# A change to a kernel

A Trainium2 kernel in raw Bass. Each change is traced through the code before it is run; then its result is given, and at the end why.

## The inputs

From the reference program:

~~~python
D_MODEL = 1024
BATCH = 1
SEQ = 256
DEPTH = 1
SSD_HEADS = 16
SSD_HEAD_DIM = 64
SSD_INNER = SSD_HEADS * SSD_HEAD_DIM
SSD_GROUPS = 2
SSD_STATE = 128
SSD_CONV = 4
SSD_CHUNK = 128
CONV_CH = SSD_INNER + 2 * SSD_GROUPS * SSD_STATE
SB_HEADS = 8
SB_HEAD_DIM = 64
SB_INNER = SB_HEADS * SB_HEAD_DIM
SB_BLOCK = 128
N_BRANCH = 2
MEM_LEN = 256
XA_HEADS = 4
XA_HEAD_DIM = 128
XA_INNER = XA_HEADS * XA_HEAD_DIM
N_EXPERTS = 32
TOP_K = 4
D_FF = D_MODEL
SWIGLU_LIMIT = 7.0
SWIGLU_ALPHA = 1.702
MOE_BLOCK = 256
EPS = 1e-6
SPLIT_Z = SSD_INNER
SPLIT_XBC = SPLIT_Z + CONV_CH
SPLIT_DT = SPLIT_XBC + SSD_HEADS
SPLIT_Q = SPLIT_DT + SB_INNER
SPLIT_K = SPLIT_Q + SB_INNER
SPLIT_V = SPLIT_K + SB_INNER
N_IN = SPLIT_V + N_BRANCH * D_MODEL
kernel_name = "hybrid_ssd_stickbreak_moe_block"
~~~

The reference program's inputs, by name, type and shape:

~~~text
x: float32 [1, 256, 1024]
mem: float32 [1, 256, 1024]
g_mix: float32 [1, 1024]
w_in: float32 [1, 1024, 6160]
conv_w: float32 [1, 4, 1536]
conv_b: float32 [1, 1536]
dt_bias: float32 [1, 16]
a_log: float32 [1, 16]
d_skip: float32 [1, 16]
g_ssd: float32 [1, 1024]
w_ssd_out: float32 [1, 1024, 1024]
w_sb_out: float32 [1, 512, 1024]
w_out: float32 [1, 1024, 1024]
g_xattn: float32 [1, 1024]
g_mem: float32 [1, 1024]
w_xq: float32 [1, 1024, 512]
w_xkv: float32 [1, 1024, 1024]
w_xo: float32 [1, 512, 1024]
g_moe: float32 [1, 1024]
w_router: float32 [1, 1024, 32]
b_router: float32 [1, 32]
w_gu: float32 [1, 32, 1024, 2048]
b_gu: float32 [1, 32, 2048]
w_down: float32 [1, 32, 1024, 1024]
b_down: float32 [1, 32, 1024]
g_final: float32 [1024]
~~~

## The kernel

This version passes the check below. Parts that the changes do not touch are left out, as marked.

~~~python
from contextlib import ExitStack
import numpy as np
import concourse.bass as bass
from concourse import mybir
F32 = mybir.dt.float32
F32R = mybir.dt.float32r
BF16 = mybir.dt.bfloat16
U32 = mybir.dt.uint32
I32 = mybir.dt.int32
ALU = mybir.AluOpType
ACT = mybir.ActivationFunctionType
AX = mybir.AxisListType
P = 128
D = 1024
T = 256
TB = T // P
KD = D // P
# ... lines 18 to 20 left out
NCB = (D + 2 * GRP * NST) // P
# ... lines 22 to 24 left out
NE, TOPK, FF = 32, 4, 1024
LIM, ALPHA = 7.0, 1.702
COL_Z, COL_XBC = 0, D
# ... lines 28 to 34 left out
SW = 512
SLOTS = 64
GE = 4
# ... lines 38 to 42 left out
PAIRS = 10
OLD_PAIRS = 8
GU_PR = KD // 2
EXP_PR = GU_PR + FF // P // 4
def stripes():
    s = [("xbc", "w_in", COL_XBC + SW * i, KD, "channel", "act") for i in range(3)]
    s += [("q", "w_in", COL_Q, KD, "channel", "dve"), ("k", "w_in", COL_K, KD, "channel", "dve"),
          ("v", "w_in", COL_V, KD, "token", "act")]
    s += [("z", "w_in", COL_Z + SW * i, KD, "token", "act") for i in range(2)]
    s += [("gate", "w_in", COL_G + SW * i, KD, "token", "act") for i in range(4)]
    for i in range(2):
        s += [("ssd_out", "w_ssd_out", SW * i, KD, "token", "dve"),
              ("sb_out", "w_sb_out", SW * i, SB_IN // P, "token", "dve")]
    s += [("xk", "w_xkv", 0, KD, "channel", "act")]
    s += [("out", "w_out", SW * i, KD, "token", "dve") for i in range(2)]
    s += [("xv", "w_xkv", H_XA * DX, KD, "token", "act")]
    s += [("xq", "w_xq", 0, KD, "channel", "act")]
    s += [("xo", "w_xo", SW * i, H_XA * DX // P, "token", "dve") for i in range(2)]
# ... lines 61 to 65 left out
CHUNKS = [(n, c) for n, st in enumerate(STRIPES) for c in range(st[3] // 4)]
# ... lines 67 to 69 left out
FRONT_CH = len(CHUNKS)
# ... lines 71 to 74 left out
    before = EMPTIED[:EMPTIED.index(n) + 1]
# ... lines 76 to 82 left out
LAST_RAW = FRONT_CH - RING_SPLIT
# ... lines 84 to 89 left out
def lo_tile(m, k):
    if m == 0:
        return ("dve", k + 1) if k < LO_HALF else ("pool", k - LO_HALF + 1)
    if m < LO_DVE:
        return "dve", KT * m - LO_HALF + k + 1
    return "pool", LO_HALF + KT * (m - LO_DVE) + k + 1
def lo_counts(m):
    return dict(lo_tile(m, k) for k in range(KT))
def lo_count(m):
    return lo_tile(m, KT - 1)
def hi_count(m, k):
    return k + 1 if m == 0 else KT + m
def halves_pair(m):
    return (HALF_SLOT + 2 * (m % SPLIT)) // 2
QUADS = 5
RING_QUADS = RING // 4
KV_QUAD, SPARE_QUAD = RING_QUADS, RING_QUADS + 1
QUAD_ORDER = [KV_QUAD, 0, 1, 2, SPARE_QUAD]
STEP_PR = BODY * EXP_PR
assert (LAST_RAW % RING_SPLIT, RING_SPLIT, X_SLOT) == (2, 5, 5)
assert STEP_PR % OLD_PAIRS == 0
assert PAIRS == 2 * QUADS and halves_pair(FRONT_CH - 3) == 3 and halves_pair(FRONT_CH - 1) == 5
DN_PR = EXP_PR - GU_PR
MAIN_PR = NE * EXP_PR
def gu_at(n, c):
    return c if n == 0 else n * EXP_PR - DN_PR + c
def dn_at(n, c):
    return (n + 1) * EXP_PR - DN_PR + GU_PR + c if n < NE - 1 else MAIN_PR - DN_PR + c
ONCE = PAIRS
# ... lines 119 to 125 stand in the diff
SHIFTED = 2 * HALVED
LAST_WHOLE = MAIN_PR // 2 - 11
def home(m):
    return (m - (ONCE < m < SHIFTED)) % PAIRS
def whole(quad):
    return HALVED <= quad <= LAST_WHOLE
def pair_sem(m):
    return home(m) - home(m) % 2 if whole(m // 2) else home(m)
def pair_filled(m):
    if m == ONCE:
        return 16
    return 16 * sum(i != ONCE and pair_sem(i) == pair_sem(m) and not (whole(i // 2) and i % 2)
                    for i in range(m + 1 if not whole(m // 2) else m - m % 2 + 1))
def last_user(m):
    return max(i for i in range(m - m % 2 if whole(m // 2) else m)
               if i != ONCE and (home(i) == home(m) or whole(m // 2) and home(i) // 2 == home(m) // 2))
TR_X, TR_Y, TR_MEM, TR_MERGED, TR_H1, TR_H2 = range(6)
NORMED = [0, 2, 4]
WARM = (14, 4)
XLO = {TR_MERGED: (2, 4)}
K_BANK = (5, 7, 4, 6)
H2_BANKS = (4, 5)
SQUARED = {"x": 1, "y": 5, "mem": 7, "h1": 8, "h2a": 9, "h2b": 10, "final0": 11, "final1": 12}
ROW_MIX, ROW_XATTN, ROW_MEM, ROW_SSD = 0, KD, 2 * KD, 3 * KD
ROW_CW = 4 * KD
ROW_CB = ROW_CW + CONV * NCB
ROW_FIN = ROW_CB + NCB
ROWS = ROW_FIN + KD
def build(nc, x_rows, columns, mem_rows, chunks, w_step, dt_bias, a_log, d_skip, g_moe, w_router, b_router,
          w_gu, b_gu, w_down, b_down, out):
    ctx = ExitStack()
    with ctx:
        def sb(name, shape, dt=F32):
            return ctx.enter_context(nc.sbuf_tensor(name, shape, dt))
# ... lines 160 to 167 left out
        h = sb("h", [P, TB, D])
# ... lines 169 to 184 left out
        aligned_of["xs"] = aligned()
        xs = sb("xs", [P, TB, D])
# ... lines 187 to 191 left out
        gates = sb("gates", [P, TB, 2 * D])
        xn_at = aligned()
        xn = sb("xn", [P, TB, D])
        kv_quad = nc.alloc_sbuf_tensor_at("kv_quad", [P, 4, CH], F32, offset=kv_at)
        aligned_of["scr"] = aligned()
        scr = sb("scr", [P, 4, 512])
        aligned_of["junk"] = aligned()
        junk_t = sb("junk", [P, 2 * TB * TABW])
        pcol = sb("pcol", [P, ROWS])
        ident = sb("ident", [P, P])
        ones = sb("ones", [P, P])
        u_strict = sb("u_strict", [P, P])
        front_tri = sb("front_tri", [P, 4, P])
        nones, u_incl, l_strict, nl_incl = (front_tri[:, i, :] for i in range(4))
        identx = sb("identx", [P, TABW])
        iota_s = sb("iota_s", [P, SLOTS])
        iota_e = sb("iota_e", [P, NE])
        wr = sb("wr", [P, KD, NE])
        gmoe = sb("gmoe", [P, KD])
        head_rows = sb("head_rows", [P, 3, H_SSD])
        brt = sb("brt", [P, NE])
        ss = sb("ss", [P, 16])
        mhalf = sb("mhalf", [P, 4])
        eps = sb("eps", [P, 1])
        lg = sb("lg", [P, TB, NE])
        top8 = sb("top8", [P, TB, 8])
        idx8 = sb("idx8", [P, TB, 8], U32)
        idxf = sb("idxf", [P, TB, TOPK])
        g4 = sb("g4", [P, TB, TOPK])
        rsm = sb("rsm", [P, 8])
        xas = sb("xas", [P, 3, 2 * H_XA])
        mask = sb("mask", [P, TB, NE], BF16)
# ... lines 224 to 230 stand in the diff
        w_dt_hi, w_dt_lo = (nc.alloc_sbuf_tensor_at(f"w_dt_{part}", [P, KD, H_SSD], F32R,
                                                    offset=aligned_of["qT"] + i * KD * H_SSD * 4)
                            for i, part in enumerate(("hi", "lo")))
        mem_lo = nc.alloc_sbuf_tensor_at("mem_lo", [P, KD, T], F32R, offset=aligned_of["xs"])
        mem_hi = nc.alloc_sbuf_tensor_at("mem_hi", [P, KD, T], F32R, offset=kv_at)
        sb_hi = nc.alloc_sbuf_tensor_at("sb_hi", [P, SB_IN // P, T], F32R, offset=aligned_of["qT"])
        sb_lo = nc.alloc_sbuf_tensor_at("sb_lo", [P, SB_IN // P, T], F32R, offset=aligned_of["scr"])
        o_hi, o_lo = (nc.alloc_sbuf_tensor_at(f"o_{name}", [P, H_XA, T], F32R,
                                              offset=aligned_of["scr"] + i * H_XA * T * 4)
                      for i, name in enumerate(("hi", "lo")))
        kT = kv[:, 0:D].rearrange("p (c t) -> p c t", t=T)
        v = kv[:, D:].rearrange("p (b d) -> p b d", b=TB)
        scr2 = small[:, 0:1024].rearrange("p (a b) -> p a b", a=2)
        cbm = small[:, 1024:1536].rearrange("p (c l) -> p c l", l=P)
        btok = small[:, 1536:1792].rearrange("p (g n) -> p g n", g=GRP)
        dt4 = small[:, 1792:2048].rearrange("p (a b h) -> p a b h", a=8, b=TB)
        junk = junk_t[:].bitcast(BF16)
        z = xbuf[:, 0:TB * D].rearrange("p (b d) -> p b d", b=TB)
        xw = xbuf[:, TB * D:TB * D + D]
        merged = z
        xdt = xn
        memx = xn
        xkT = xn[:, 0, :].rearrange("p (c t) -> p c t", t=T)
        xv = xn[:, 1, :].rearrange("p (b d) -> p b d", b=TB)
        dfac_hi, dfac_lo = (nc.alloc_sbuf_tensor_at(f"dfac_{part}", [P, 2, 512], F32R,
                                                    offset=gates_at + i * 2 * 512 * 4)
                            for i, part in enumerate(("hi", "lo")))
        da_hi = nc.alloc_sbuf_tensor_at("da_hi", [P, TB, H_SSD], F32R, offset=small_at + 1792 * 4)
        strict_r = nc.alloc_sbuf_tensor_at("strict_r", [P, P], F32R, offset=gates_at + 4 * 512 * 4)
        x_scale = nc.alloc_sbuf_tensor_at("x_scale", [P, T], F32, offset=gates_at + 3 * 2 * 512 * 4)
        efac = scr[:, 2:4, :]
        s0 = scr[:, 0:2, :]
        dtT = scr[0:H_SSD, 2, 0:T]
        gfac = scr2
        SBC = 3 * P
        xcf = xcT[:].rearrange("p c t -> p (c t)")
        sp = [xcf[:, 768 * i:768 * (i + 1)].rearrange("p (a b) -> p a b", a=2) for i in range(2)]
        wsb = [xcf[:, 768 * (2 + i):768 * (3 + i)].rearrange("p (a b) -> p a b", a=2) for i in range(2)]
        xqT = kT
        hn2 = xn
        prob = xbuf[:, 0:TB * D].rearrange("p (u m) -> p u m", m=T)
        probT = small[:].rearrange("p (h m t) -> p h m t", h=H_XA, m=TB)
        rankx, gatex = (junk_t[:, i * TB * TABW:(i + 1) * TB * TABW].rearrange("p (b e) -> p b e", b=TB)
                        for i in range(2))
        bgu = front_tri[:].rearrange("p a b -> p (a b)")
        hn_hi = nc.alloc_sbuf_tensor_at("hn_hi", [P, TB, D], F32R, offset=h_at)
        hn_lo = nc.alloc_sbuf_tensor_at("hn_lo", [P, TB, D], F32R, offset=xn_at)
# ... lines 278 to 284 stand in the diff
        gl = xbuf[:, 0:512]
        ul = xbuf[:, 512:1024]
        sg = xbuf[:, 1024:1536]
        actv = xbuf[:, 1536:2048]
        actT = xbuf[:, 2048:2560].rearrange("p (c s) -> p c s", c=8)
        yb = xbuf[:, 2560:3072]
        nT_flat = nT[:].rearrange("p k t -> p (k t)")
        actT_last = nT_flat[:, 0:512].rearrange("p (c s) -> p c s", c=8)
        hotT_last = nT_flat[:, 512:768].rearrange("p (b t) -> p b t", b=TB)
        onehot = scr[:, 0, :].rearrange("p (b e s) -> p b e s", b=TB, e=GE)
        onehot_r = nc.alloc_sbuf_tensor_at("onehot_r", [P, TB, GE, SLOTS], F32R, offset=aligned_of["scr"])
        gatehot = scr[:, 1:3, :].rearrange("p b (e u s) -> p b e u s", e=GE, u=2)
        oh4 = scr[:, 2, 0:TB * TOPK * NE].rearrange("p (b j e) -> p b j e", b=TB, j=TOPK)
        ohg = xbuf[:, 2048:2048 + TB * TOPK * NE].rearrange("p (b j e) -> p b j e", b=TB, j=TOPK)
        hotT = scr[:, 3, 2 * P:4 * P].rearrange("p (b t) -> p b t", b=TB)
        sel = scr[:, 3, 0:GE * SLOTS].rearrange("p (e s) -> p e s", e=GE)
        def pair_rows(t):
            return t[:].rearrange("p b (c q k) -> p b c k q", q=P, k=4)
        def paired(t):
            return t[:].rearrange("p b (c k q) -> p b c k q", k=4, q=P)
        def ring_slot(m):
            return ring[:, slot(m), :]
        def quad_home(q):
            r = QUAD_ORDER[q]
            return {KV_QUAD: kv_quad, SPARE_QUAD: spare_quad}[r][:, :, :] if r >= RING_QUADS else \
                ring[:, 4 * r:4 * r + 4, :]
        def pair_home(q):
            return quad_home(q // 2)[:, 2 * (q % 2):2 * (q % 2) + 2, :]
        def main_pair(m):
            return once[:, :, :] if m == ONCE else pair_home(home(m))
        def main_full(m):
            return once_in if m == ONCE else pair_full[pair_sem(m)]
        def quadrant(i):
            return slice(NE * i, NE * i + NE)
        ps = ctx.enter_context(nc.psum_tensor("ps", [P, 8, 512], F32))
        x_in, prm_in, dtw_in, mem_in, late_in, moe_in = map(
            sem, ("x_in", "prm_in", "dtw_in", "mem_in", "late_in", "moe_in"))
# ... lines 322 to 325 left out
        chunk_used = sem("chunk_used")
# ... lines 327 to 356 left out
        rt_done, rt_max, rt_exp, rt_mask, rk_done, rk_ready, gt_out = map(
            sem, ("rt_done", "rt_max", "rt_exp", "rt_mask", "rk_done", "rk_ready", "gt_out"))
# ... lines 359 to 372 left out
        def low_part(eng, ops, name, m, tiles=range(KT)):
            eng.wait_ge(slot_full[slot(m)], filled(m))
            for k in tiles:
                eng.wait_ge(hi_ready, hi_count(m, k))
                c = slice(k * SW, (k + 1) * SW)
# ... lines 378 to 383 left out
        def _(sp_):
# ... lines 385 to 403 left out
            def first_free(q):
                r, late = QUAD_ORDER[q // 2], q % 2
                if r == 0:
                    eng, count = lo_count(LAST_RAW + 1 if late else FRONT_CH - 1)
                    sp_.wait_ge(lo_ready[eng], count)
                elif r == 1 and not late:
                    eng, count = lo_count(LAST_RAW + 2)
                    sp_.wait_ge(lo_ready[eng], count)
                    sp_.wait_ge(chunk_used, products_done(FIRST["xq"]))
                elif r == KV_QUAD and not late:
                    sp_.wait_ge(xa_lg, H_XA)
                    sp_.wait_ge(chunk_used, products_done(FIRST["xv"]))
# ... lines 416 to 418 left out
                elif r != SPARE_QUAD:
                    sp_.wait_ge(chunk_used, next(m for m in range(FRONT_CH - SPLIT, FRONT_CH)
# ... lines 421 to 423 left out
            for m, (n, c) in enumerate(CHUNKS):
# ... lines 425 to 427 left out
                if m == 0:
                    half = LO_HALF * SW
# ... lines 430 to 439 left out
                if m == RING_SPLIT + 1:
                    sp_.dma_start(wr[:].rearrange("p (c k) n -> p c k n", k=4),
# ... lines 442 to 449 left out
                if m == CHUNK_AT[(FIRST["xk"], 0)]:
                    fetch_down(main_pair(dn_at(0, 0)), 0, 0, main_full(dn_at(0, 0)))
                if m == CHUNK_AT[(FIRST["xk"], 1)]:
                    sp_.wait_ge(sb_o, 4)
                    for i in range(4):
                        sp_.dma_start(bgu[quadrant(i), :], b_gu[0, :, i * SW:(i + 1) * SW]).then_inc(moe_in, 16)
                if m == CHUNK_AT[(FIRST["xv"], 0)]:
                    sp_.wait_ge(chunk_used, products_done(FIRST["sb_out"] + 2))
                    fetch_down(main_pair(dn_at(0, 1)), 0, 1, main_full(dn_at(0, 1)))
                if m == CHUNK_AT[(FIRST["xq"], 0)]:
                    first_free(1)
                    fetch_gate_up(main_pair(1), 0, 1, main_full(1))
            def pair_free(m):
                if m < dn_at(0, 0):
                    first_free(home(m))
                elif m == ONCE:
                    sp_.wait_ge(seeded, TB)
                    sp_.wait_ge(tr_done, 4 * TR_H2 + 4)
                    sp_.wait_ge(rt_done, TB)
                else:
                    sp_.wait_ge(chunk_used, FRONT_CH + last_user(m) + 1)
            for n, c in EARLY:
                m = gu_at(n, c)
                pair_free(m)
                fetch_gate_up(main_pair(m), n, c, main_full(m))
            for n in range(2, NE + 1):
                for c in range(GU_PR):
                    if n < NE:
                        m = gu_at(n, c)
# ... lines 479 to 492 stand in the diff
                        if not whole(m // 2):
                            pair_free(m)
                            fetch_down(main_pair(m), n - 1, c, main_full(m),
                                       tail_full if m == MAIN_PR - 1 else None)
                        elif c == 0:
                            pair_free(m)
                            fetch_down_quad(m, n - 1)
            def overflow_pairs(it, g):
                for j in range(BODY):
                    for c in range(EXP_PR):
                        m = j * EXP_PR + c
                        sp_.wait_ge(chunk_used, it * STEP_PR + (FRONT_CH + MAIN_PR + m - OLD_PAIRS + 1))
                        w, full = pair_home(m % OLD_PAIRS), over_full[m % OLD_PAIRS]
                        if c < GU_PR:
                            fetch_gate_up(w, g * BODY + j, c, full)
                        else:
                            fetch_down(w, g * BODY + j, c - GU_PR, full)
            with sp_.If(overflow_cond(sp_)):
                sp_.wait_ge(chunk_used, FRONT_CH + MAIN_PR)
                with sp_.Fori(0, NPASS - 1) as p_:
                    with sp_.Fori(0, NIT) as g:
                        overflow_pairs(p_ * NIT + g, g)
            for b in range(TB):
                sp_.wait_ge(out_ready, b + 1)
                sp_.dma_start(out[0, b * P:(b + 1) * P, :], xn[:, b, :]).then_inc(out_sem, 16)
            sp_.wait_ge(out_sem, 16 * TB)
        @block.gpsimd
        def _(pool):
            def root(name, c0, cols, width, dve_sums=0):
# ... lines 522 to 524 left out
                s = ss[:, c0:c0 + cols]
# ... lines 526 to 528 left out
                nc.gpsimd.tensor_tensor(s, s, mhalf[:, 0:cols], ALU.pow).then_inc(rstd, 1)
            roots = [0]
            nc.gpsimd.memset(ident[:], 0.0).then_inc(consts, 1)
# ... lines 532 to 536 left out
            nc.gpsimd.affine_select(out=ident[:], in_=ident[:], compare_op=ALU.not_equal, fill=1.0, base=0,
# ... lines 538 to 549 left out
            for i in range(4):
                one = ident[quadrant(i), quadrant(i)]
                if i:
                    pool.wait_ge(consts, 5 + 4 + 2 + 2 * i)
                nc.gpsimd.tensor_copy(identx[quadrant(i), 0:NPASS * NE].rearrange("p (a e) -> p a e", e=NE),
                                      one.unsqueeze(1).broadcast_to([NE, NPASS, NE])).then_inc(consts, 1)
                pool.wait_ge(consts, 5 + 4 + 2 + 2 * i + 1)
                nc.gpsimd.tensor_copy(identx[quadrant(i), NPASS * NE:], one[:, 0:TABW - NPASS * NE]).then_inc(consts, 1)
# ... lines 558 to 561 left out
            nc.gpsimd.tensor_tensor(wr[:], wr[:], gmoe[:].unsqueeze(2).broadcast_to([P, KD, NE]),
# ... lines 563 to 567 left out
            root("y", 4, 4, D // GRP)
            low_part(pool, nc.gpsimd, "pool", 23)
            root("mem", 2, 2, D)
            for m in range(24, 38):
                low_part(pool, nc.gpsimd, "pool", m)
            root("h1", 8, 2, D, 2)
            for m in range(38, FRONT_CH):
                low_part(pool, nc.gpsimd, "pool", m)
            root("h2a", 10, 1, D)
            root("h2b", 11, 1, D)
            pool.wait_ge(rounded, 1)
            nc.gpsimd.tensor_tensor(back_lo[:], hn2[:, :, SW:], back_hi[:], ALU.subtract).then_inc(hn_lo_ready, 1)
            pool.wait_ge(rounded, 3)
            nc.gpsimd.tensor_tensor(hn_lo[:], hn2[:], hn_hi[:], ALU.subtract).then_inc(hn_lo_ready, 1)
            root("final0", 12, 1, D)
            root("final1", 13, 1, D)
        N_CONST = 5 + 4 + 2 + 4 * 2
        @block.tensor
        def _(pe):
# ... lines 587 to 609 left out
            def channel_products(n, src, c, b0, tiles):
# ... lines 611 to 627 left out
                i.then_inc(chunk_used, 1)
            def first_products(c, b0, passes):
# ... lines 630 to 646 left out
                i.then_inc(chunk_used, 1)
# ... lines 648 to 661 left out
            def token_products(n, src, c, b0, tiles, blocks=range(TB), middle=None):
# ... lines 663 to 678 left out
                if b == TB - 1:
                    i.then_inc(chunk_used, 1)
                elif n == FIRST["xo"] + 1:
                    i.then_inc(xo_half, 1)
            def transposes(n, src):
                for half in range(2):
                    for b in range(TB):
                        if half == 0:
                            pe.wait_ge(stripe_out["dve"], emptied(FIRST["sb_out"] + 2)[1])
                        for k in range(4):
                            i = nc.tensor.transpose(ps[:, 4 + 2 * b + half, k * P:(k + 1) * P],
                                                    src[:, b, (4 * half + k) * P:(4 * half + k + 1) * P], ident[:])
                        i.then_inc(tr_done, 1)
            def pair_transposes(src, quarters):
                for j in quarters:
                    for k in (2 * j, 2 * j + 1):
                        for b in range(TB):
                            i = nc.tensor.transpose(ps[:, K_BANK[j], k % 2 * T + b * P:k % 2 * T + (b + 1) * P],
                                                    src[:, b, k * P:(k + 1) * P], ident[:])
# ... lines 698 to 701 left out
            def scale_row():
                pe.wait_ge(consts, 5)
                pe.wait_ge(rstd, 1)
                for b in range(TB):
                    i = mm(ps[:, 5, b * P:(b + 1) * P], ss[:, b:b + 1].broadcast_to([P, P]), ident[:],
# ... lines 707 to 727 left out
            for b in range(TB):
                i = nc.tensor.transpose(ps[:, 4, b * H_SSD:(b + 1) * H_SSD], dtT[:, b * P:(b + 1) * P],
                                        ident[0:H_SSD, 0:H_SSD])
# ... lines 731 to 743 left out
            def xs_transposes(half):
                if half:
                    pe.wait_ge(xs_out, 2)
                for b in range(TB):
                    for k in range(4):
                        i = nc.tensor.transpose(ps[:, 6 + b, k * P:(k + 1) * P],
                                                xcT[:, 4 * half + k, b * P:(b + 1) * P], ident[:])
# ... lines 751 to 755 left out
            for g in range(GRP):
                i = nc.tensor.transpose(ps[:, 4, g * P:(g + 1) * P], xcT[:, 8 + g, 0:P], ident[:])
# ... lines 758 to 807 left out
            def sb_logits(i):
# ... lines 809 to 815 left out
                for e in range(2):
                    r = slice(64 * e, 64 * e + 64)
# ... lines 818 to 868 left out
            pair_transposes(xs, (0, 1))
            stripe(FIRST["gate"] + 3, xT, parts=(1,), blocks=second)
            pe.wait_ge(sb_out, 4)
            pair_transposes(xs, (2, 3))
# ... lines 873 to 902 left out
            for hd in range(H_XA):
                pe.wait_ge(xa_prob, hd + 1)
                for mb in range(TB):
                    for b in range(TB):
                        i = nc.tensor.transpose(ps[:, 4 + hd, mb * T + b * P:mb * T + (b + 1) * P],
                                                prob[:, 2 * hd + b, mb * P:(mb + 1) * P], ident[:])
# ... lines 909 to 922 left out
            def h_transposes(half, b, bank):
                for k in range(4):
                    i = nc.tensor.transpose(ps[:, bank, k * P:(k + 1) * P], pair_rows(h)[:, b, half, k, :], ident[:])
                i.then_inc(tr_done, 1)
            def router(half, b):
                for k in range(4 * half, 4 * half + 4):
                    i = mm(ps[:, 6 + b, 0:NE], nT[:, k, b * P:(b + 1) * P], wr[:, k, :],
# ... lines 930 to 950 left out
            def bias(e):
                for i in range(4):
                    q, half = i // 2, i % 2
                    mm(ps[64 * half:64 * half + 64, 4 + q, :], sel[quadrant(i), e, :], bgu[quadrant(i), :],
# ... lines 955 to 961 left out
            pe.wait_ge(moe_in, 64)
            pe.wait_ge(sel_ready, 1)
            bias(0)
            def gather(k0):
                for k in range(2):
                    c = slice((k0 + k) * P, (k0 + k + 1) * P)
                    for b in range(TB):
                        hot = onehot_r[:, b, :, :].rearrange("p e s -> p (e s)")
                        mm(ps[:, 7, k * T:(k + 1) * T], hn_hi[:, b, c], hot, start=(b == 0), stop=False)
                        i = mm(ps[:, 7, k * T:(k + 1) * T], hn_lo[:, b, c], hot, start=False, stop=(b == 1))
                i.then_inc(gathered, 1)
            def first_gather(k0):
                if k0 == 0:
                    pe.wait_ge(hot_ready, 1)
                    pe.wait_ge(normed_act, 2)
                bank = 7 - k0 // 2 % 2
                for k in range(2):
                    for b in range(TB):
                        i = mm(ps[:, bank, k * T:(k + 1) * T], hn2[:, b, (k0 + k) * P:(k0 + k + 1) * P],
                               onehot[:, b, :, :].rearrange("p e s -> p (e s)"), start=(b == 0), stop=(b == 1))
                i.then_inc(gathered, 1)
            def back_gather(k0):
                pe.wait_ge(rounded, 2)
                pe.wait_ge(hn_lo_ready, 1)
                pe.wait_ge(gather_out, k0 // 2 - 1)
                bank = 7 - k0 // 2 % 2
                for k in range(2):
                    c = slice((k0 - 4 + k) * P, (k0 - 3 + k) * P)
                    for b in range(TB):
                        mm(ps[:, bank, k * T:(k + 1) * T], back_hi[:, b, c], first_hot[:, b, :],
                           start=(b == 0), stop=False)
                        i = mm(ps[:, bank, k * T:(k + 1) * T], back_lo[:, b, c], first_hot[:, b, :],
                               start=False, stop=(b == 1))
                i.then_inc(gathered, 1)
            def turn_gates():
                pe.wait_ge(rt_mask, 3)
# ... lines 998 to 1005 stand in the diff
                for b in range(TB):
                    if b and each:
                        i.then_inc(done, 1)
                    for half in range(2):
                        r = slice(64 * half, 64 * half + 64)
                        i = mm(ps[:, 2 * b + half, :], hot[r, b, :], yb[r, :], start=False, stop=False,
# ... lines 1012 to 1019 stand in the diff
                    g = pcol[:, ROW_FIN + 4 * half + c:ROW_FIN + 4 * half + c + 1].broadcast_to([P, P])
                    i = mm(ps[:, 7, c * P:(c + 1) * P], g, ident[:], start=True, stop=True)
                i.then_inc(fin_done, 1)
            def gate_up(j, homes, with_gathers=False, between=None):
                xg = xgT[j // GE]
                for k in range(KD):
                    if with_gathers and k % 2 == 0:
                        pe.wait_ge(gather_out, k // 2 + 1)
                    if k % 2 == 0:
                        full, count, gu = homes(k // 2)
                        pe.wait_ge(full, count)
                    w = gu[:, k % 2, :]
                    for q in range(2):
                        for half in range(2):
                            i = mm(ps[64 * half:64 * half + 64, 4 + q, :],
                                   xg[:, k, (j % GE) * SLOTS:(j % GE + 1) * SLOTS],
                                   w[:, q * FF + half * 512:q * FF + half * 512 + 512],
                                   start=False, stop=(k == KD - 1), skip_group_check=True)
                    if k % 2:
                        i.then_inc(chunk_used, 1)
                    if with_gathers and k == 3:
                        back_gather(4)
                        back_gather(6)
                    if between is not None and k == 3:
                        between()
            def down(homes, tail=False, between=None, turned=actT):
                for k in range(FF // P):
                    if between is not None and k == 4:
# ... lines 1048 to 1058 left out
                    if k % 4 == 3:
                        i.then_inc(chunk_used, 1)
            def main_home(m):
                return main_full(m), pair_filled(m), main_pair(m)
            def turn_hot(j, bank=6):
                for b in range(TB):
                    i = nc.tensor.transpose(ps[:, bank, b * P:(b + 1) * P],
                                            gatehot[:, b, j % GE].rearrange("p u s -> p (u s)"), ident[:])
                i.then_inc(ht_done, 1)
            def turn_act():
                for c in range(8):
                    for half in range(2):
                        r = slice(64 * half, 64 * half + 64)
                        i = mm(ps[r, 7, c * 64:(c + 1) * 64], actv[r, c * 64:(c + 1) * 64], ident[r, r],
# ... lines 1073 to 1078 left out
            for n in range(NE):
# ... lines 1080 to 1083 left out
                    pe.wait_ge(gather_out, n + GE)
                gate_up(n % BODY, lambda c, n=n: main_home(gu_at(n, c)), with_gathers=n == 0,
                        between=turn_first if n == 1 else None)
                if n == 0:
                    pe.wait_ge(gu_read, 1)
                    bias(1)
                    continue
                pe.wait_ge(at_out, n)
                ks = GATHERED_IN.get(n, ())
                if n == GE - 1 or ks and n % GE == 0:
                    pe.wait_ge(hot_ready, n // GE + 2)
                if n == GE - 1:
                    pe.wait_ge(hn_lo_ready, 2)
                if ks:
                    gather(ks[0])
                pe.wait_ge(ht_out, n)
                def second_gather():
                    pe.wait_ge(gather_out, GATHERS_BY[n - 1] + 1)
                    gather(ks[1])
                def turn_last():
                    pe.wait_ge(gu_read, NE)
                    pe.wait_ge(act_ready, NE)
                    turn_act()
                    turn_hot(NE - 1, 4)
                down(lambda c, n=n: main_home(dn_at(n - 1, c)),
                     between=turn_last if n == NE - 1 else second_gather if len(ks) > 1 else None)
                if len(ks) > 2:
                    pe.wait_ge(gather_out, GATHERS_BY[n - 1] + 2)
                    gather(ks[2])
# ... lines 1113 to 1119 stand in the diff
                        pe.wait_ge(sel_ready, n // GE + 2)
                    pe.wait_ge(gu_read, n + 1)
                    bias((n + 1) % GE)
                if n == 1:
                    pe.wait_ge(seeded, TB)
                pe.wait_ge(yb_ready, n + 1)
                combine()
                if n == NE - 1:
                    break
                if len(ks) > 3:
                    pe.wait_ge(gather_out, GATHERS_BY[n - 1] + 3)
                    gather(ks[3])
                if n == TURNED_IN:
                    turn_gates()
                if ks:
                    pe.wait_ge(gather_out, GATHERS_BY[n])
                if n in FIN_IN:
                    pe.wait_ge(fin_out, n - FIN_IN[0] + 1)
                pe.wait_ge(act_ready, n + 1)
                turn_act()
                if n == TURNED_IN:
                    pe.wait_ge(gt_out, 1)
                    pe.wait_ge(rk_ready, 1)
                turn_hot(n)
            pe.wait_ge(ht_out, NE)
            pe.wait_ge(at_out, NE)
            down(lambda c: main_home(dn_at(NE - 1, c)), tail=True, turned=actT_last)
            def overflow_experts(it):
                def over_home(m):
                    return (over_full[m % OLD_PAIRS],
                            it * (16 * STEP_PR // OLD_PAIRS) + 16 * (m // OLD_PAIRS + 1), pair_home(m % OLD_PAIRS))
                for j in range(BODY):
# ... lines 1152 to 1170 left out
                    down(lambda c: over_home(j * EXP_PR + GU_PR + c))
# ... lines 1172 to 1193 left out
        def _(act):
# ... lines 1195 to 1207 left out
            def splits_to(last):
                for m in range(split[0], min(last + 1, FRONT_CH)):
                    if m >= SPLIT:
                        act.wait_ge(chunk_used, m - SPLIT + 1)
                    act.wait_ge(slot_full[slot(m)], filled(m))
                    af(w_hi[:, m % SPLIT, :], ring_slot(m), ACT.Copy).then_inc(hi_ready, 1)
                    split[0] = m + 1
            def empty(n, func=ACT.Copy, scale=1.0, ahead=True):
# ... lines 1216 to 1218 left out
                act.wait_ge(chunk_used, products_done(n))
# ... lines 1220 to 1225 left out
                else:
                    dst = {"v": lambda: v[:, :, :], "xv": lambda: xv,
                           "z": lambda: z[:, :, i * SW:(i + 1) * SW],
                           "gate": lambda: gates[:, :, i * SW:(i + 1) * SW]}[name]()
# ... lines 1230 to 1235 left out
            def root(c0, cols):
                act.wait_ge(sq_done, sq[0])
                s = ss[:, c0:c0 + cols]
                af(s, s, ACT.Sqrt, bias=eps[:], scale=1.0 / D).then_inc(deviation, 1)
            act.wait_ge(consts, 4)
            step(af(rsm[:, 0:1], eps[:], ACT.Sqrt, bias=eps[:], scale=1.0 / D))
            def first_high(tiles):
                act.wait_ge(*((first_in, 16) if tiles[0] < LO_HALF else (slot_full[slot(0)], filled(0))))
                for k in tiles:
                    c = slice(k * SW, (k + 1) * SW)
                    af(w_hi[:, 0, c], ring_slot(0)[:, c], ACT.Copy).then_inc(hi_ready, 1)
                split[0] = 1
            def high_tiles(tr, hi, gain, quarters, ready):
                for j in quarters:
                    act.wait_ge(tr_done, 4 * tr + j + 1)
                    for k in (2 * j, 2 * j + 1):
                        af(hi[:, k, :], ps[:, K_BANK[j], k % 2 * T:(k % 2 + 1) * T], ACT.Copy,
# ... lines 1253 to 1259 left out
            af(w_dt_hi[:], w_dt[:], ACT.Copy).then_inc(dt_hi, 1)
# ... lines 1261 to 1264 left out
            for n in range(3):
                splits_to(products_done(n) + SPLIT - 2)
                act.wait_ge(chunk_used, products_done(n))
# ... lines 1268 to 1275 left out
            af(dtT, ps[0:H_SSD, 4, 0:T], ACT.Copy).then_inc(dt_taken, 1)
# ... lines 1277 to 1288 left out
            def xs_copy(half):
                act.wait_ge(xs_tr, half + 1)
                for b in range(TB):
                    af(xs[:, b, half * 512:(half + 1) * 512], ps[:, 6 + b, :], ACT.Copy).then_inc(xs_out, 1)
# ... lines 1293 to 1296 left out
            af(btok[:].rearrange("p g n -> p (g n)"), ps[:, 4, 0:GRP * NST], ACT.Copy).then_inc(xs_out, 1)
            act.wait_ge(consts, 9)
            act.wait_ge(da_ready, 2)
            def low_factor(j):
# ... lines 1301 to 1303 left out
                for i4 in range(4):
                    af(dfac_lo[:, j % 2, i4 * P:(i4 + 1) * P], u_incl, ACT.Copy,
# ... lines 1306 to 1331 left out
            af(s0, ps[:, 6:8, :], ACT.Copy).then_inc(st_out, 1)
# ... lines 1333 to 1362 left out
            for b in range(TB):
                for g in range(GRP):
                    squares(xs[:, b, g * 512:(g + 1) * 512], 4 + 2 * b + g)
# ... lines 1366 to 1383 left out
            for half in range(2):
                for b in range(TB):
                    act.wait_ge(tr_done, 4 * TR_MERGED + 2 * half + b + 1)
                    af(xT_hi[:, 4 * half:4 * half + 4, b * P:(b + 1) * P],
                       ps[:, 4 + 2 * b + half, :].rearrange("p (k t) -> p k t", k=4),
                       ACT.Copy).then_inc(xhi_ready, 1)
# ... lines 1390 to 1401 left out
            af(xqT[:, 0:2, :], ps[:, 2 * (n % 2), :].rearrange("p (c t) -> p c t", t=T), ACT.Copy,
               scale=DX ** -0.5).then_inc(xq_out, 1)
            act.wait_ge(chunk_used, products_done(n))
            af(xqT[:, 2:4, :], ps[:, 2 * (n % 2) + 1, :].rearrange("p (c t) -> p c t", t=T), ACT.Copy,
# ... lines 1406 to 1413 left out
            for hd in range(2, H_XA):
                act.wait_ge(xa_tr, hd + 1)
                af(probT[:, hd].rearrange("p m t -> p (m t)"), ps[:, 4 + hd, :], ACT.Copy).then_inc(xa_trout, 1)
            for i in range(2):
                act.wait_ge(xa_o, i + 1)
                af(o_hi[:, 2 * i:2 * i + 2, :].rearrange("p h t -> p (h t)"), ps[:, 4 + i, :],
                   ACT.Copy).then_inc(xa_oout, 1)
            def h2_copy(half, b, bank, nth):
                act.wait_ge(tr_done, 4 * TR_H2 + nth)
                af(nT[:, 4 * half:4 * half + 4, b * P:(b + 1) * P], ps[:, bank, :].rearrange("p (k t) -> p k t", k=4),
                   ACT.Copy).then_inc(h2_act, 1)
            def norm_block(b):
                act.wait_ge(rstd, 5 + b)
                af(paired(hn2)[:, b], pair_rows(h)[:, b], ACT.Copy, scale=ss[:, 10 + b:11 + b]).then_inc(normed_act, 1)
# ... lines 1428 to 1436 left out
            for b in range(TB):
                af(ps[:, 2 * b:2 * b + 2, :].rearrange("p a d -> p (a d)"), h[:, b], ACT.Copy).then_inc(seeded, 1)
            act.wait_ge(normed_act, 2)
            af(back_hi[:], hn2[:, :, SW:], ACT.Copy).then_inc(rounded, 1)
            act.wait_ge(hot_ready, 1)
            af(first_hot[:], onehot.rearrange("p b e s -> p b (e s)"), ACT.Copy).then_inc(rounded, 1)
            act.wait_ge(rt_max, 1)
            for b in range(TB):
                af(g4[:, b, :], top8[:, b, 0:TOPK], ACT.Exp, bias=rsm[:, b:b + 1],
                   accum_out=rsm[:, 2 + b:3 + b]).then_inc(rt_exp, 1)
            def gate(n):
                act.wait_ge(gl_ready, n + 1)
                af(sg, gl, ACT.Sigmoid, scale=ALPHA).then_inc(sg_ready, 1)
            def take_hot(n, dst=hotT, bank=6):
                act.wait_ge(ht_done, n + 1)
                af(dst.rearrange("p b t -> p (b t)"), ps[:, bank, 0:2 * P], ACT.Copy).then_inc(ht_out, 1)
            def take_act(n, dst=actT):
                act.wait_ge(at_done, n + 1)
                af(dst.rearrange("p c s -> p (c s)"), ps[:, 7, :], ACT.Copy).then_inc(at_out, 1)
            def take_gain(i):
                act.wait_ge(fin_done, i + 1)
                half = slice(i % 2 * SW, (i % 2 + 1) * SW)
                af(gfin[:, half], ps[:, 7, :], ACT.Copy).then_inc(fin_out, 1)
            for n in range(NE):
                gate(n)
                if n in FIN_IN:
                    take_gain(n - FIN_IN[0])
                if n == 2:
                    act.wait_ge(chunk_used, FRONT_CH + ONCE + 1)
                    act.wait_ge(gathered, GE)
# ... lines 1467 to 1473 stand in the diff
                else:
                    take_act(n, actT_last)
                    take_hot(n, hotT_last, 4)
            with act.If(overflow_cond(act)):
                act.wait_ge(comb_done, NE - 1)
                act.wait_ge(ht_out, NE)
                af(hotT, hotT_last, ACT.Copy).then_inc(hot_kept, 1)
                with act.Fori(1, NPASS) as p_:
                    with act.Fori(0, NIT) as g:
                        for j in range(BODY):
                            n = (p_ * NIT + g) * BODY + j
                            gate(n)
                            take_hot(n)
                            take_act(n)
                act.wait_ge(chunk_used, FRONT_CH + NPASS * NE * EXP_PR)
                act.wait_ge(ht_out, NPASS * NE)
                af(hotT_last, hotT, ACT.Copy).then_inc(hot_kept, 1)
                take_gain(2)
                take_gain(3)
            for b in range(TB):
                act.wait_ge(y_done, b + 1)
                squares(ps[:, 2 * b:2 * b + 2, :].rearrange("p a d -> p (a d)"), 12 + b)
        @block.vector
        def _(dve):
            V = nc.vector
            count = [0]
            def step(ins):
                count[0] += 1
                ins.then_inc(dve_step, 1)
# ... lines 1503 to 1539 left out
            def channel_stripe(n):
                dve.wait_ge(chunk_used, products_done(n))
# ... lines 1542 to 1614 left out
            for b in range(TB):
                i = V.tensor_tensor(xdt[:, b, :].rearrange("p (h d) -> p h d", d=PD),
                                    xs[:, b, :].rearrange("p (h d) -> p h d", d=PD), heads(dt4[:, 4, b, :]), ALU.mult)
# ... lines 1618 to 1621 left out
            def skip_term(b):
                xb = xs[:, b, :].rearrange("p (h d) -> p h d", d=PD)
                step(V.tensor_tensor(xb, xb, heads(head_rows[:, 2, :]), ALU.mult))
            def take_y(b, half):
                dve.wait_ge(ydiag, 4 * b + 2 * half + 2)
                yy = xs[:, b, half * 512:(half + 1) * 512]
# ... lines 1628 to 1658 left out
            step(V.tensor_tensor(xs[:, 1, :], xs[:, 1, :], gfac[:].rearrange("p a b -> p (a b)"), ALU.add))
# ... lines 1660 to 1690 left out
            V.tensor_tensor(xs[:], xs[:], z, ALU.mult).then_inc(y_full, 1)
# ... lines 1692 to 1698 left out
            for b in range(TB):
                step(V.tensor_scalar(xs[:, b, 0:512], xs[:, b, 0:512], ss[:, 4 + 2 * b:5 + 2 * b], None, ALU.mult))
                V.tensor_scalar(xs[:, b, 512:], xs[:, b, 512:], ss[:, 5 + 2 * b:6 + 2 * b], None,
# ... lines 1702 to 1716 left out
            for n in range(2):
                c = slice(n * SW, (n + 1) * SW)
                s = FIRST["ssd_out"] + 2 * n
                dve.wait_ge(chunk_used, products_done(s))
# ... lines 1721 to 1724 left out
                dve.wait_ge(chunk_used, products_done(s))
                step(V.tensor_tensor(stick, stick, gates[:, :, D + n * SW:D + (n + 1) * SW], ALU.mult))
# ... lines 1727 to 1730 left out
            for half in range(2):
                for b in range(TB):
                    dve.wait_ge(xhi_ready, 2 * half + b + 1)
                    k, t = slice(4 * half, 4 * half + 4), slice(b * P, (b + 1) * P)
                    V.tensor_tensor(xT_lo[:, k, t], ps[:, 4 + 2 * b + half, :].rearrange("p (k t) -> p k t", k=4),
                                    xT_hi[:, k, t], ALU.subtract).then_inc(xlo_ready, 1)
            def add_stripe(name, n):
                s = FIRST[name] + n
                hc = h[:, :, n * SW:(n + 1) * SW]
                dve.wait_ge(chunk_used, products_done(s))
# ... lines 1741 to 1750 left out
            for hd in range(H_XA):
                dve.wait_ge(xa_lg, hd + 1)
                u = slice(2 * hd, 2 * hd + 2)
# ... lines 1754 to 1756 left out
            for hd in range(H_XA):
                dve.wait_ge(xa_exp, 2 * hd + 2)
                u = slice(2 * hd, 2 * hd + 2)
# ... lines 1760 to 1772 left out
            def add_block(b):
                hc = h[:, b, SW:2 * SW]
# ... lines 1775 to 1786 left out
            dve.wait_ge(chunk_used, products_done(n))
# ... lines 1788 to 1832 left out
            V.tensor_reduce(gate_d[:], ohg.rearrange("p b j e -> p b e j"), AX.X, ALU.add).then_inc(rt_mask, 1)
# ... lines 1834 to 1836 left out
            for p_ in range(NPASS):
                c = slice(p_ * NE, (p_ + 1) * NE)
                if p_:
                    step(V.tensor_scalar(rankx[:, :, c], r0, -float(SLOTS * p_), None, ALU.add))
                step(V.tensor_copy(gatex[:, :, c], gate_d[:]))
# ... lines 1842 to 1855 left out
            def activations(n, used):
                dve.wait_ge(chunk_used, used)
# ... lines 1858 to 1867 left out
            def take_down(used, combined):
                dve.wait_ge(chunk_used, used)
# ... lines 1870 to 1872 left out
            for n in range(NE):
# ... lines 1874 to 1877 left out
                activations(n, FRONT_CH + gu_at(n, GU_PR))
# ... lines 1879 to 1883 left out
                if n > 0:
                    take_down(FRONT_CH + dn_at(n - 1, DN_PR), n - 1 if n > 1 else None).then_inc(yb_ready, 1)
# ... lines 1886 to 1888 left out
                if n == TURNED_IN:
                    dve.wait_ge(gt_out, 1)
# ... lines 1891 to 1893 left out
            def overflow_experts(it):
                for j in range(BODY):
                    n = it * BODY + (NE + j)
                    take_down(it * STEP_PR + (FRONT_CH + MAIN_PR + j * EXP_PR), n - 1).then_inc(yb_ready, 1)
                    if j % GE == 0:
                        selections(it * 2 + (NIT * 2 + j // GE), n)
                    activations(n, it * STEP_PR + (FRONT_CH + MAIN_PR + j * EXP_PR + GU_PR))
# ... lines 1901 to 1904 left out
            with dve.If(overflow_cond(dve)):
# ... lines 1906 to 1913 left out
                dve.wait_ge(chunk_used, FRONT_CH + NPASS * NE * EXP_PR)
                dve.wait_ge(comb_done, NPASS * NE - 1)
                dve.wait_ge(fin_out, 4)
            take_down(FRONT_CH + NE * EXP_PR, NE - 1).then_inc(yb_last, 1)
# ... lines 1918 to 1923 left out
_INS = ["x_rows", "columns", "mem_rows", "chunks", "w_step", "dt_bias", "a_log", "d_skip", "g_moe",
        "w_router", "b_router", "w_gu", "b_gu", "w_down", "b_down"]
def laid_out(inputs):
# ... lines 1927 to 1935 left out
    for n, c in CHUNKS:
        _, mat, col, _, _, _ = STRIPES[n]
        chunks.append(by_partition(np.asarray(inputs[mat])[0, c * 4 * P:(c + 1) * 4 * P, col:col + SW]).reshape(P, CH))
# ... lines 1939 to 1941 left out
def kernel(**inputs):
# ... lines 1943 to 1951 left out
    args.append(nc.dram_tensor("out_h", (1, T, D), F32, kind="ExternalOutput").ap())
# ... lines 1953 to 1955 left out
~~~

## The check

Each version is built for the chip and then run in the instruction-level simulator with its race detector on. The run must end, and the outputs must be finite and agree with the reference within bounds. A version can fail by a data race, a semaphore race, a deadlock, NaN or inf, wrong values, a read of memory that it has not written, or a refusal by the build. The simulator fills memory that was never written with NaN and refuses most reads of bytes that still belong to an earlier tile.

## Change 1, to the kernel above

~~~diff
--- before.py
+++ after.py
@@ -119,7 +119,8 @@
 GATHERED_IN = {3: (0, 2, 4, 6), **{n: (2 * (n % GE),) for n in range(GE, NE - GE)}}
 GATHERS_BY = {n: GE + sum(len(GATHERED_IN.get(i, ())) for i in range(n + 1)) for n in range(NE)}
 TURNED_IN = 6
-BIASED_IN = (29, 30)
+BIASED_IN = (8, 9)
+BDN_COLS = D // 4
 FIN_IN = (28, 29)
 EARLY = [(0, 3), (1, 0), (1, 1), (0, 2), (0, 0), (1, 2), (1, 3)]
 HALVED = 5 * QUADS
@@ -224,7 +225,7 @@
         ones_b = sb("ones_b", [P, P], BF16)
         strict_b = sb("strict_b", [P, P], BF16)
         gate_d = sb("gate_d", [P, TB, NE])
-        gateT = sb("gateT", [2 * NE, TB, P])
+        gateT = sb("gateT", [P, TB, P])
         cnt_f = sb("cnt_f", [P, 1])
         cnt_i = sb("cnt_i", [P, 1], I32)
         w_dt = nc.alloc_sbuf_tensor_at("w_dt", [P, KD, H_SSD], F32, offset=aligned_of["xs"])
@@ -278,7 +279,7 @@
         back_hi, back_lo = (nc.alloc_sbuf_tensor_at(f"back_{part}", [P, TB, SW], F32R, offset=xbuf_at + i * TB * SW * 4)
                             for i, part in enumerate(("hi", "lo")))
         first_hot = nc.alloc_sbuf_tensor_at("first_hot", [P, TB, GE * SLOTS], F32R, offset=aligned_of["scr"] + 512 * 4)
-        bdn = xs[:, 0, 0:SW]
+        bdn = wr[:].rearrange("p k n -> p (k n)")
         gfin = xs[:, 1, :]
         xgT = [xs[:].rearrange("p b d -> p (b d)").rearrange("p (k s) -> p k s", k=KD),
                nT]
@@ -479,14 +480,13 @@
                         if not whole(m // 2):
                             pair_free(m)
                             fetch_gate_up(main_pair(m), n, c, main_full(m))
+                            if m == ONCE:
+                                for i in range(4):
+                                    sp_.dma_start(bdn[quadrant(i), :], b_down[0, :, i * BDN_COLS:(i + 1) * BDN_COLS]
+                                                  ).then_inc(moe_in, 16)
                         elif c % 2 == 0:
                             pair_free(m)
                             fetch_quad(m, n, c)
-                if n == NE - 3:
-                    sp_.wait_ge(chunk_used, FRONT_CH + gu_at(NE - GE - 1, GU_PR))
-                    for half in range(2):
-                        sp_.dma_start(bdn[quadrant(half), :], b_down[0, :, half * SW:(half + 1) * SW]
-                                      ).then_inc(moe_in, 16)
                 for c in range(DN_PR):
                     if n >= 2:
                         m = dn_at(n - 1, c)
@@ -998,8 +998,8 @@
                 mm(ps[:, 6, T:T + NE], ones_b[:], mask[:, 0, :], start=True, stop=False)
                 mm(ps[:, 6, T:T + NE], ones_b[:], mask[:, 1, :], start=False, stop=True).then_inc(rk_done, 1)
                 for b in range(TB):
-                    for half in range(2):
-                        t = mm(ps[quadrant(half), 6, b * P:(b + 1) * P], gate_d[:, b, :], ident[:],
+                    for i in range(4):
+                        t = mm(ps[quadrant(i), 6, b * P:(b + 1) * P], gate_d[:, b, :], ident[:],
                                start=True, stop=True)
                 t.then_inc(rk_done, 1)
             def combine(done=comb_done, each=False, hot=hotT):
@@ -1012,8 +1012,9 @@
                                skip_group_check=True)
                 i.then_inc(done, 1)
             def down_bias(b):
-                for half in range(2):
-                    mm(ps[:, 2 * b + half, :], gateT[quadrant(half), b, :], bdn[quadrant(half), :],
+                for i in range(4):
+                    cols = slice(i % 2 * BDN_COLS, (i % 2 + 1) * BDN_COLS)
+                    mm(ps[:, 2 * b + i // 2, cols], gateT[quadrant(i), b, :], bdn[quadrant(i), :],
                        start=False, stop=False, skip_group_check=True)
             def final_gain(half):
                 for c in range(4):
@@ -1113,7 +1114,7 @@
                 if n in FIN_IN:
                     final_gain(n - FIN_IN[0])
                 if n in BIASED_IN:
-                    pe.wait_ge(moe_in, 64 + 32)
+                    pe.wait_ge(moe_in, 64 + 64)
                     down_bias(n - BIASED_IN[0])
                 if n < NE - 1:
                     if n % GE == GE - 1:
@@ -1467,7 +1468,7 @@
                     af(hn_hi[:], hn2[:], ACT.Copy).then_inc(rounded, 1)
                 if n == TURNED_IN:
                     act.wait_ge(rk_done, 3)
-                    af(gateT[:].rearrange("p b t -> p (b t)"), ps[0:2 * NE, 6, 0:T], ACT.Copy).then_inc(gt_out, 1)
+                    af(gateT[:].rearrange("p b t -> p (b t)"), ps[:, 6, 0:T], ACT.Copy).then_inc(gt_out, 1)
                 if n < NE - 1:
                     take_act(n)
                     take_hot(n)
~~~

### Trace

1. The diff, in order.
 - `BIASED_IN` moves from (29, 30) to (8, 9); `BDN_COLS = D // 4` = 256 is new.
 - `gateT` goes from 64 to 128 partitions.
 - `bdn` moves from `xs[:, 0, 0:SW]` to the whole of `wr`, viewed as [128, 256].
 - SP issues four `b_down` DMAs on `moe_in`, at `m == ONCE`. The block at `n == NE - 3`, with its `chunk_used` wait and two DMAs, goes.
 - `turn_gates` writes four quadrants of bank 6 instead of two.
 - `down_bias` issues four matmuls per block into banks 2b and 2b+1, in 256-column pieces.
 - PE waits for `moe_in` at 128 instead of 96.
 - ACT copies 128 partitions of bank 6 into `gateT`.

2. Shapes. `wr` is [P, 8, 32], so `p (k n)` gives 256 columns per partition. `bdn[quadrant(i), :]` is [32, 256], and `b_down[0, :, i*256:(i+1)*256]` is [32 experts, 256]. Together i = 0..3 fill all 128 partitions. `gateT` keeps TB*P*4 = 1024 bytes per partition. By the page on Bass an allocation with fewer partitions already reserves those bytes on all 128, so it takes no more space.

3. Gate transposes. For each b, i = 0..3 writes `ps[quadrant(i), 6, b*P:(b+1)*P]`, K = 128 and M = 32, so columns 0..255 of bank 6 hold the gates on all four quadrants. The counts occupy columns 256..287. Each `start=True` clears bits, not data, over its quadrant, and nothing later accumulates on the finished counts. ACT waits for `rk_done` at 3, and the last transpose raises it; MATMULs complete in program order, as the Trainium skill's TensorE page states. All 128 partitions are therefore written before the wider copy reads them.

4. Is `gateT` ready for n = 8? It is written at n = `TURNED_IN` = 6. PE waits for `gt_out` at 1 before `turn_hot(6)`, so the reads at n = 8 and 9 follow it on the same queue. That suspicion closes.

5. Column mapping. i = 0: bank 2b, columns 0..255. i = 1: bank 2b, 256..511. i = 2: bank 2b+1, 0..255. i = 3: bank 2b+1, 256..511. Output column i*256 matches `bdn[quadrant(i)]`. Adding the bias at n = 8 or 9 rather than 29 or 30 changes only the place in the sum; `seeded` was awaited at n = 1, before it.

6. Are the bytes of `wr` free? The numbers: EXP_PR = 4 + 2 = 6, DN_PR = 2, so `gu_at(2, 0)` = 12 - 2 + 0 = 10 = `ONCE`. HALVED = 25, so `whole(5)` is false and the branch runs once, at n = 2, c = 0. Before it, `pair_free(10)` waits for `seeded` at TB, `tr_done` at 4*TR_H2+4 and `rt_done` at TB. The router matmuls are the readers of `wr`; the line that increments `rt_done` is left out, but by its name and count TB it follows the routers of both blocks. Pool's multiply by `gmoe` comes before those reads. On the printed lines the overwrite of `wr` is ordered.

7. Now `moe_in`. The four `bgu` DMAs give 4*16 = 64, and PE meets them with `pe.wait_ge(moe_in, 64)` before `bias(0)`. The four new DMAs add another 64 on the same semaphore. The question is whether SP can issue those before PE has passed its wait at 64.

8. The SP queue up to that point: the front chunks, then `EARLY`, then n = 2. The `EARLY` pairs are 3, 4, 5, 2, 0, 6, 7; all lie below `dn_at(0, 0)` = 8, so each takes `first_free`, whose printed waits are on `lo_ready`, `xa_lg` and front `chunk_used` counts. None needs a product of the expert loop. `pair_free(10)` adds three waits. `tr_done` comes from `h_transposes`; `seeded` comes from ACT's copies of `h` into banks 0..3, which read nothing that `bias(0)` produces; `rt_done` belongs to the router. In PE's program the router and transposes stand before `pe.wait_ge(moe_in, 64)`.

9. So PE may still stand before the wait at 64 while SP starts the `b_down` DMAs. SP itself never waits on `moe_in` for the `bgu` loads. The DMA page of the Trainium skill says that two DMAs in flight on one semaphore can fill each other's count and that completion is not FIFO per issuing engine. The value 64 can then be made of some `b_down` increments and an incomplete set of `bgu` ones, and `bias(0)` could read `bgu` early. In practice the `bgu` loads were issued much sooner, but no semaphore orders them before the new ones.

10. What did the removed block supply? `sp_.wait_ge(chunk_used, FRONT_CH + gu_at(NE - GE - 1, GU_PR))` could be met only after PE had run `gate_up` of expert 27, well past the wait at 64. The old 32 increments were therefore ordered after that wait. The change drops this edge and puts none in its place. The other wait, `64 + 64`, equals the full total of 128 and is sound alone.

11. A second place: `down_bias`. The matmuls i = 0 and i = 1 use K rows 0..31 and 32..63, two different row tiles, and both write bank 2b on all 128 partitions. The old pair wrote banks 2b and 2b+1. The Trainium skill's PSUM page says that different row tiles may not write the same bank at the same time and that software must synchronise them; between these two matmuls stands nothing. `combine` keeps its two row halves in separate banks, and `bias` separates its same-bank writes by output partitions. This is a real hazard, reached at n = 8; whether the simulator reports it for two instructions of one queue is not decided by any printed line.

12. Weighing. Shapes, columns, the `wr` reuse and `gateT` close. Two faults stay. The `moe_in` one arises at the start of the expert loop, and its missing order is visible on the printed lines under any schedule, since no path leads from PE's wait to SP's new DMAs. The row-tile collision comes later, at n = 8, and depends on how the conflict is modelled. The forecast is a semaphore race on `moe_in`, with a PSUM conflict in `down_bias` second.

Verdict before the run: it fails with a semaphore race (chance of passing: 17 in 100).

### Result

The version failed with a data race.

~~~text
PsumBankConflict: PSUM bank conflict (core 0): PE WRITE(ps) and the earlier PE WRITE(ps) both use PSUM bank 0, partitions 0-31, and nothing orders them: the earlier instruction is PE instruction #2400 and engine PE is only synchronized with PE instructions through #2343. PSUM collision: two Tensor Engine matmuls from different row tiles (stationary operands at SBUF partitions 0 and 32, tiling mode 32x128) write the same PSUM bank quadrant (partitions 0-127 and 0-127) without ordering. The PE array runs different row tiles of one tiling mode concurrently; on trn2 this is NRT error 1004 (PSUM_COLLISION) at 4 or more fp32 columns per matmul and silently wrong sums at 1-2 columns.
Prior Instruction I-4204 :  PE Matmult wait:S[moe_in]>=128 out=[dt.float32@ps_set:[[4096, 128], [1, 256]]] in=[dt.float32@wr_set:[[256, 32], [1, 256]], dt.float32@gateT_set:[[256, 32], [1, 128]]] start_tensor_calc=False stop_tensor_calc=False tile_size=(32, 128) tile_position=(0, 0) 
Current Instruction I-4205 :  PE Matmult out=[dt.float32@ps_set+256:[[4096, 128], [1, 256]]] in=[dt.float32@wr_set+8192:[[256, 32], [1, 256]], dt.float32@gateT_set+8192:[[256, 32], [1, 128]]] start_tensor_calc=False stop_tensor_calc=False tile_size=(32, 128) tile_position=(32, 0) 
~~~

## Trying a fix

Step 11 found it: PE I-4204 and I-4205 are `down_bias` matmuls i = 0 and 1, row tiles 0 and 32, both in bank 0. Each bank's halves need ordering; expert 9's `at_out` wait supplies it. Step 9's missing `moe_in` order, not reported, gets a wait too.

~~~diff
--- before.py
+++ after.py
@@ -482,4 +482,5 @@
                             fetch_gate_up(main_pair(m), n, c, main_full(m))
                             if m == ONCE:
+                                sp_.wait_ge(moe_in, 64)
                                 for i in range(4):
                                     sp_.dma_start(bdn[quadrant(i), :], b_down[0, :, i * BDN_COLS:(i + 1) * BDN_COLS]
@@ -1012,9 +1013,11 @@
                                skip_group_check=True)
                 i.then_inc(done, 1)
-            def down_bias(b):
-                for i in range(4):
-                    cols = slice(i % 2 * BDN_COLS, (i % 2 + 1) * BDN_COLS)
-                    mm(ps[:, 2 * b + i // 2, cols], gateT[quadrant(i), b, :], bdn[quadrant(i), :],
-                       start=False, stop=False, skip_group_check=True)
+            def down_bias(part):
+                cols = slice(part * BDN_COLS, (part + 1) * BDN_COLS)
+                for b in range(TB):
+                    for half in range(2):
+                        rows = quadrant(2 * half + part)
+                        mm(ps[:, 2 * b + half, cols], gateT[rows, b, :], bdn[rows, :],
+                           start=False, stop=False, skip_group_check=True)
             def final_gain(half):
                 for c in range(4):
~~~

At n = 8 the four matmuls go to four different banks, and so at n = 9. Between them `turn_act` of expert 8 raises `at_done`, ACT raises `at_out`, and PE waits for 9 before the second set. Every column still gets its bias once. The new SP wait needs only the four earlier `bgu` loads, so no deadlock. What remains is a fault hidden behind n = 8, such as a left-out reader of `wr` or `xs`; a pass is likely. Chance of passing: 87 in 100.

The patched version passed the check.

The run confirms that the split ends the conflict on bank 0; the patched version was not run on a chip. The patch cures the fault: a bank's two halves fall in different experts. It gives up only the one-call bias per block. That `turn_act` raises `at_done` rests on a left-out line, though `take_act` waits for it. That the SP wait at 64 is needed is not proven. That the readers of `wr` are done before SP overwrites it rests on the left-out line that raises `rt_done`, and on the pass.

## Why change 1 failed

Disjoint columns do not help: the rule, stated by the message and by the PSUM page of the Trainium skill, is that two row tiles of one tiling mode may not write one bank and quadrant together, and queue order does not keep them apart. Before the change `ps[:, 2 * b + half, :]` gave each of a block's two row tiles its own bank.

A chip would be harmed: the skill page gives error 1004 at 4 or more columns, and here there are 256.

The trace in hindsight. Step 11 named the right pair and rule but left open whether the simulator reports it for "two instructions of one queue", and step 12 put it second. Yet the rule it cited concerns exactly two TensorE writes. The loop shows them adjacent, with no wait, at full 128-column width of the array, so the collision does not depend on another engine's schedule.

The forecast rested on step 9, the `moe_in` count. The failing run reported no such race, although it reached the matmul that waits for 128. Step 9's "no semaphore orders them" and step 12's "under any schedule" were too strong. The patched version adds a wait there, so its pass does not settle whether the order was safe without it, in the simulator or on a chip.

To carry over. When a change splits a K = 64 or smaller matmul group into more row tiles, list bank, output partitions, tile size and stationary start row for every pair with no wait or explicit drain between them, adjacent or not: writes from different row tiles of one tiling mode into one bank and quadrant need in between an explicit drain or a wait that covers the end of the first, even on one queue and at disjoint columns.
